# A change to a kernel

A Trainium2 kernel in raw Bass. Each change is traced through the code before it is run; then its result is given, and at the end why.

## The inputs

From the reference program:

~~~python
D_MODEL = 1024
BATCH = 1
SEQ = 512
DEPTH = 1
NSA_HEADS = 8
NSA_KV_GROUPS = 2
NSA_HEAD_DIM = 64
CMP_LEN = 32
CMP_STRIDE = 16
CMP_HIDDEN = 256
SEL_BLOCK = 64
SEL_TOPK = 16
WINDOW = 512
MLA_HEADS = 8
MLA_NOPE = 64
MLA_ROPE = 32
MLA_V = 64
MLA_Q_RANK = 384
MLA_KV_RANK = 256
ROPE_THETA = 10000.0
D_FF = 4 * D_MODEL
Q_BLOCK = 128
EPS = 1e-6
FORCE_BONUS = 1000.0
NSA_HG = NSA_HEADS // NSA_KV_GROUPS
NSA_Q_DIM = NSA_HEADS * NSA_HEAD_DIM
NSA_KV_DIM = NSA_KV_GROUPS * NSA_HEAD_DIM
IN_SPLITS = (NSA_Q_DIM, NSA_KV_DIM, NSA_KV_DIM, NSA_KV_DIM, NSA_KV_DIM, NSA_KV_DIM, NSA_KV_DIM,
             3 * NSA_HEADS, MLA_Q_RANK, MLA_KV_RANK, MLA_ROPE, D_MODEL, D_MODEL)
IN_DIM = sum(IN_SPLITS)
MIX_WIDTH = D_MODEL
M_HEADS = 4
M_HEAD_DIM = (MIX_WIDTH // 2) // M_HEADS
M_WIDTH = M_HEADS * M_HEAD_DIM
CONV_WIDTH = 4
CHUNK = 64
D_HEADS = 4
D_HEAD_DIM = (MIX_WIDTH // 2) // (2 * D_HEADS)
D_WIDTH = D_HEADS * 2 * D_HEAD_DIM
P_HEADS = 8
N_KEYS = 128
P_TOPK = 16
def setup_inputs(seed=0):
    out = dict(first_inputs(seed))
    for name, value in second_inputs(seed + 1).items():
        if name != "x":
            out[name + "_2"] = value
    return out
def setup_inputs(seed=0):
    import zlib
    import numpy as np
    out = dict(_drawn_inputs(seed))
    spreads = {}
    factors = {'b_ada': 3.286,
     'g_mix': 4.855,
     'pe_ck': 8.0,
     'w_ck1': 2.669,
     'pe_cv': 6.224,
     'g_cq': 8.0,
     'g_ckv': 8.0,
     'ada_b_2': 3.416,
     'norm1_g_2': 8.0,
     'conv_b_2': 25.184,
     'mlstm_norm_g_2': 8.0,
     'lambda_q1_2': 3.866,
     'lambda_k1_2': 3.61,
     'lambda_q2_2': 4.738,
     'lambda_k2_2': 4.072,
     'diff_norm_g_2': 8.0,
     'norm2_g_2': 8.0,
     'peer_w_query_2': 3.432,
     'peer_sub_keys_2': 3.425,
     'peer_u_2': 3.867,
     'peer_v_2': 3.453,
     'final_g_2': 8.416}
    for name, (base, spread) in spreads.items():
        noise = np.random.default_rng([zlib.crc32(name.encode()), seed]).standard_normal(out[name].shape)
        drawn = base * np.exp(spread * noise) if base else spread * noise
        out[name] = __import__('jax').numpy.asarray(drawn.astype(out[name].dtype))
    for name, factor in factors.items():
        out[name] = (out[name] * factor).astype(out[name].dtype)
    return out
~~~

## The kernel

This version passes the check below. Parts that the changes do not touch are left out, as marked.

~~~python
from contextlib import ExitStack
import numpy as np
import concourse.bass as bass
from concourse import mybir
ALU = mybir.AluOpType
ACT = mybir.ActivationFunctionType
AXX = mybir.AxisListType.X
F32 = mybir.dt.float32
U32 = mybir.dt.uint32
P = 128
D = 1024
S = 512
T = S // P
KD = D // P
FF = 4 * D
EPS = 1e-6
BIG = 1e30
NH, NG, HG, DH = 8, 2, 4, 64
NC = S // 16 - 1
# ... lines 20 to 23 left out
PH, PK, NKEY = 8, 16, 128
NEXP = NKEY * NKEY
NSLOT = PH * PK
GRP = 8
# ... lines 28 to 62 left out
def build(nc, ap, out):
    with ExitStack() as ctx:
        def sb(name, shape, dt=F32):
            return ctx.enter_context(nc.sbuf_tensor(name, shape, dt))
        def sem(name):
            return ctx.enter_context(nc.semaphore(name))
        PS = ctx.enter_context(nc.psum_tensor("PS", [P, 8, 512], F32))
        ring = [sb(f"ring{i}", [P, BLK]) for i in range(2)]
        xT = sb("xT", [P, KD, S])
        hT = sb("hT", [P, KD, S])
# ... lines 73 to 83 left out
        def area(kib, *dims, parts=P):
            n = int(np.prod(dims))
            o = int(kib * 256)
            assert o + n <= ARENA, (kib, dims)
            a = arena[0:parts, o:o + n]
            if len(dims) == 2:
                return a.rearrange("p (a b) -> p a b", a=dims[0])
            if len(dims) == 3:
                return a.rearrange("p (a b c) -> p a b c", a=dims[0], b=dims[1])
            return a
# ... lines 94 to 96 left out
        def const(name, rows=slice(0, P)):
            return cst[rows, CCOL[name]:CCOL[name] + dict(CONSTS)[name]]
# ... lines 99 to 104 left out
        vm = area(64, T, S)
        alibi = area(72, 8, S)
# ... lines 107 to 117 stand in the diff
        stk = [area(108, 3, S), area(114, 3, S)]
        adaw = [area(32, BLK), area(48, BLK)]
# ... lines 120 to 129 left out
        mv = area(57, T, S)
# ... lines 131 to 134 left out
        abcm = area(99, 4, S)
        catT = hT
# ... lines 137 to 144 stand in the diff
        diag = area(104, GRP, P)
        fgrow = area(108, D)
        eidx = area(112, T, NSLOT).bitcast(U32)
        gate = area(114, T, NSLOT)
        dots = area(116, NSLOT)
# ... lines 150 to 161 stand in the diff
        def small(a, n, rows=slice(0, P)):
            return smalls[rows, a:a + n]
        hid = small(0, 124)
        hb = small(124, 2)
        kcT = small(126, NC)
# ... lines 167 to 173 stand in the diff
        ss4 = small(40, 16)
        dots8 = small(60, 8)
        w8 = small(68, 8)
        idx8 = small(76, 8).bitcast(U32)
# ... lines 178 to 184 left out
        ada_loaded = [sem("ada_loaded0"), sem("ada_loaded1")]
# ... lines 186 to 191 left out
        class Own:
            def __init__(self, eng, s):
                self.eng, self.s, self.n = eng, s, 0
# ... lines 195 to 208 left out
        def tile(i):
            return slice(i * P, (i + 1) * P)
        def bank(b, n=512, rows=slice(0, P)):
            return PS[rows, b, 0:n]
# ... lines 213 to 226 left out
        def norm_pe(pe, name, n):
# ... lines 228 to 230 left out
            for c in range(n):
                pe.wait_ge(nrm_sq, b + c + 1)
                pe.matmul(bank(7), ones[:, :], sq[:, c % 2, :], start=(c == 0), stop=(c == n - 1)).then_inc(nrm_mm, 1)
        def norm_dve(dve, own, name, src, n, dst, gain):
# ... lines 235 to 238 left out
            dve.tensor_scalar(rstd[:, :], bank(7), 1.0 / (n * P), EPS, ALU.mult, ALU.add).then_inc(nrm_ms, 1)
# ... lines 240 to 244 left out
        def ada_sum(dve, own, n, vec):
            dve.wait_ge(ada_loaded[n % 2], 16 * (n // 2 + 1))
# ... lines 247 to 282 left out
        def layer_pe_loop(pe, name, nblk, kc, act_in, n=512):
            per = BLK // kc // P
            with pe.Fori(0, nblk // 2) as i:
                for s in range(2):
                    pe.wait_ge(w_loaded[s], i * 16 + 16 * (BLOCK0[name] // 2 + 1))
                    w = ring[s][:, :].rearrange("p (k m) -> p k m", k=kc)
                    for m in range(per):
                        j = s * per + m
                        pe.wait_ge(evac, i * (2 * per) + EV0[name] + j - 1)
                        for k in range(kc):
                            ins = pe.matmul(bank(j % 2, n), w[:, k, m * P:(m + 1) * P], act_in(k),
# ... lines 294 to 301 stand in the diff
                self.exped = sem(f"{name}_exped")
                self.turned = sem(f"{name}_turned")
                self.copied = sem(f"{name}_copied")
                self.summed = sem(f"{name}_summed")
                self.banks_free = sem(f"{name}_banks_free")
                self.tok_ready = sem(f"{name}_tok_ready")
                self.tok_turned = sem(f"{name}_tok_turned")
                self.tok_out = sem(f"{name}_tok_out")
                self.ms_ready = sem(f"{name}_ms_ready")
# ... lines 311 to 343 stand in the diff
                        if t > 0:
                            pe.wait_ge(self.tok_out, t)
                        for c in range(4):
                            ins = pe.transpose(PS[:, 7, tile(c)], otok[:, tile(c)], ident)
# ... lines 348 to 421 stand in the diff
            for t in range(T):
                def q(h):
                    g = h // HG
# ... lines 425 to 432 stand in the diff
                        own(dve.tensor_scalar(ssf, ssf, -1e20, None, ALU.max))
                        return dve.tensor_tensor(s3, s3, ssf.unsqueeze(2).to_broadcast([P, HG, NC]), ALU.subtract)
                    U.append(dict(
                        tile=t, tcols=512, trows=NC,
                        scores=lambda b, g=g, kc=kc, t=t: [
                            (zT[g * DH:(g + 1) * DH, a, tile(t)], kc, PS[:, b, 32 * a:32 * a + NC]) for a in range(HG)],
                        weigh=weigh,
                        exp=lambda act, b: act.activation(
                            prob[:, b, 0:P].rearrange("p (h j) -> p h j", h=HG)[:, :, 0:NC],
                            sneg[:, b, 0:P].rearrange("p (h j) -> p h j", h=HG)[:, :, 0:NC], ACT.Exp, scale=NSA_SCALE),
# ... lines 443 to 451 stand in the diff
                        g = h // HG
                        r = 24 * (t % 2) + 8 * (br + 1) + h
                        U.append(softmax_unit(
# ... lines 455 to 461 stand in the diff
            for t in range(T):
                for h in range(NH):
                    r = 24 * (t % 2) + h
# ... lines 465 to 471 stand in the diff
            for t in range(T):
                for p in range(2):
                    for h in range(MH):
                        r = 24 * (t % 2) + MH * p + h
                        U.append(softmax_unit(
# ... lines 477 to 483 stand in the diff
            for t in range(T):
                for h in range(MH):
                    n = (t + 1) * P
                    r = 24 * (t % 2) + h
                    def decay(act, b, h=h, t=t):
                        nm = tok8[:, 8 * t + h:8 * t + h + 1]
                        if t > 0:
                            act.activation(sneg[:, b, 0:t * P], abc[:, h, 0:t * P], ACT.Exp, bias=nm)
                        return act.activation(sneg[:, b, tile(t)], abcm[:, h, tile(t)], ACT.Exp, bias=nm)
                    U.append(dict(
# ... lines 494 to 514 stand in the diff
            own(dve.reciprocal(coef, coef))
            own(dve.tensor_tensor(coef, coef, gtok[:, 24 * t:24 * t + 24], ALU.mult))
            own(dve.tensor_tensor(heads(otok, NH), heads(bank(4), NH), per_head(coef[:, 0:8], NH, DH), ALU.mult))
            own(dve.tensor_tensor(heads(otmp, NH), heads(bank(5), NH), per_head(coef[:, 8:16], NH, DH), ALU.mult))
            own(dve.tensor_tensor(otok, otok, otmp, ALU.add))
            ins = dve.tensor_tensor(heads(otmp, NH), heads(bank(6), NH), per_head(coef[:, 16:24], NH, DH), ALU.mult)
            ins.then_inc(nsa.banks_free, 1)
            dve.wait_ge(nsa.banks_free, t + 1)
            dve.tensor_tensor(otok, otok, otmp, ALU.add).then_inc(nsa.tok_ready, 1)
        def mla_finish(dve, own, t):
# ... lines 525 to 528 left out
            ins.then_inc(mla.banks_free, 1)
        def head_ms(dve, own, att):
            own(dve.tensor_tensor(otmp, otok, otok, ALU.mult))
            own(dve.tensor_reduce(ss4[:, 0:4], heads(otmp, MH), AXX, ALU.add))
            dve.tensor_scalar(ss4[:, 0:4], ss4[:, 0:4], 1.0 / P, EPS, ALU.mult, ALU.add).then_inc(att.ms_ready, 1)
        def mls_finish(dve, own, t):
# ... lines 535 to 540 left out
            ins.then_inc(mls.banks_free, 1)
            dve.wait_ge(mls.banks_free, t + 1)
            head_ms(dve, own, mls)
        def dif_finish(dve, own, t):
# ... lines 545 to 549 left out
            ins.then_inc(dif.banks_free, 1)
            dve.wait_ge(dif.banks_free, t + 1)
# ... lines 552 to 567 left out
        nsa.finish_a, nsa.out_act = nsa_finish, onT
        mla.finish_a, mla.out_act = mla_finish, omT
        mla.tok_ready = mla.banks_free
        mls.finish_a, mls.finish_b, mls.root, mls.out_dve = mls_finish, head_norm(mls), ss4[:, 0:4], mls_out
        dif.finish_a, dif.finish_b, dif.root, dif.out_dve = dif_finish, head_norm(dif), ss4[:, 0:4], dif_out
# ... lines 573 to 578 left out
        dot_cp = sem("dots_copied")
        sk_loaded, sk_done = sem("subkeys_loaded"), sem("subkey_scores")
        wexp_ok, diag_ok, pe_used = sem("expert_weights"), sem("diagonals"), sem("slots_used_pe")
# ... lines 582 to 587 left out
        tt_pe, tt_ev = sem("token_turned"), sem("token_copied")
        pk_ev, pk_top = sem("peer_scores_copied"), sem("peer_scores_used")
        pk_mx, pk_ex = sem("peer_gate_max"), sem("peer_gate_exp")
# ... lines 591 to 603 stand in the diff
                src = n if n < BLOCK0["pqb"] else n - 4
                sp.dma_start(ring[n % 2][:, :], ap["wstream"][src]).then_inc(w_loaded[n % 2], 16)
            for t in range(T):
                sp.wait_ge(fin_ok, t + 1)
                sp.dma_start(out[t * P:(t + 1) * P, :], acc[:, 0, :]).then_inc(stored, 16)
            sp.wait_ge(stored, 16 * T)
        @block.tensor
        def _(pe):
# ... lines 612 to 743 left out
                return pe.matmul(o, pqt[:, c, tile(t)], skw[:, c, :], start=True, stop=True)
            def turn(src, t, half, b):
# ... lines 746 to 751 stand in the diff
                    g = BLOCK0["pqa"] + n
                    if m == 0:
                        block_arrived(pe, g)
                        w = ring[g % 2][:, :].rearrange("p (k m) -> p k m", k=KD)
                    chunk_pe(pe, "pqa", j, [w[:, k, tile(m)] for k in range(KD)], [hT[:, k, 0:256] for k in range(KD)], n=256)
                if 3 <= j < 19 and j % 2 == 1:
# ... lines 758 to 767 stand in the diff
                                start=True, stop=True)
            ins.then_inc(g2_pe, 1)
            def scores_of(t):
                pe.wait_ge(pk_ev, PH - 1 + t)
# ... lines 772 to 778 left out
            for t in range(T):
                if t > 0:
                    pe.wait_ge(tile_read, t)
                    if t + 1 < T:
                        for half in range(2):
                            ins = turn(hT, t + 1, half, half)
                        ins.then_inc(tt_pe, 1)
                        pe.wait_ge(tt_ev, 4 + t)
# ... lines 787 to 794 left out
                for r in range(NSLOT // GRP):
                    for q in range(GRP // 2):
                        n = (t * (NSLOT // GRP) + r) * (GRP // 2) + q
                        pe.wait_ge(diag_ok, n + 1)
                        pe.wait_ge(u_land[2 * q + 1], 16 * ((2 * t + 1) * (NSLOT // GRP) + r + 1))
# ... lines 800 to 802 left out
                        ins.then_inc(pe_used, 2)
# ... lines 804 to 809 left out
        def _(act):
# ... lines 811 to 820 left out
            for j in range(18):
                act.wait_ge(mm_done, MM0[n] + j + 1)
                if j < 14:
                    act.activation(zT[:, j, :], bank(j % 2), ACT.Copy).then_inc(evac, 1)
                else:
                    act.activation(vtok[:, j - 14, :], bank(j % 2, 256), ACT.Copy).then_inc(evac, 1)
# ... lines 827 to 835 left out
            for r in range(2):
                act.wait_ge(c_pe, 1 + r)
                act.wait_ge(c_mm, r) if r else None
                for hc in range(2):
                    act.activation(hid[:, hc * 62:(hc + 1) * 62], PS[:, 2 * r + hc, 0:2 * NC], ACT.Silu,
                                   bias=hb[:, hc:hc + 1]).then_inc(c_hid, 1)
# ... lines 842 to 889 left out
            act.activation(grow[32:36, 1, :], grow[32:36, 1, :], ACT.Ln, bias=1.0).then_inc(gr_act, 1)
            act.wait_ge(gr, 1)
            act.activation(grow[0:4, 6, :], grow[0:4, 5, :], ACT.Copy, scale=-1.0).then_inc(gr_act, 1)
            act.activation(grow[0:4, 7, :], grow[0:4, 3, :], ACT.Exp, scale=-1.0).then_inc(gr_act, 1)
            act.wait_ge(gr_pe, 1)
            act.activation(abc, PS[:, 0:4, :], ACT.Copy).then_inc(gr_act, 1)
# ... lines 896 to 898 left out
            act.activation(lamc[:, 2:4], lamc[:, 0:2], ACT.Exp).then_inc(lam_e, 1)
# ... lines 900 to 905 left out
            act.dma_start(fgrow, ap["fgrow"]).then_inc(g2_ev, 16)
# ... lines 907 to 912 stand in the diff
                    act.activation(pqt[:, j, 0:256], bank(j % 2, 256), ACT.Copy).then_inc(evac, 1)
                if j >= 4 and j % 2 == 0:
                    h = (j - 4) // 2
# ... lines 916 to 939 stand in the diff
                    act.activation(h2tok[:, (t + 1) % 2, :].rearrange("p (a n) -> p a n", a=2), PS[:, 0:2, :],
                                   ACT.Copy).then_inc(tt_ev, 1)
                act.wait_ge(dot_cp, NSLOT // GRP * (t + 1) + 1)
                act.activation(dots, dots, ACT.Gelu).then_inc(gl_done, 1)
                act.wait_ge(wexp_ok, t + 1)
                for r in range(NSLOT // GRP):
                    for q in range(GRP // 2):
                        n = (t * (NSLOT // GRP) + r) * (GRP // 2) + q
                        if n >= GRP:
                            act.wait_ge(pe_used, GRP + 2 * (n - GRP + 1))
                        e = r * GRP + 2 * q + 1
                        act.activation(diag[:, n % GRP, :], ident, ACT.Copy, scale=wexp[:, t, e:e + 1]).then_inc(diag_ok, 1)
                    if r == 11 and t < T - 2:
                        copy_scores(t + 2)
                if t < T - 1:
                    act.wait_ge(pk_mx, t + 2)
                    act.activation(gate[:, t + 1, :], gate[:, t + 1, :], ACT.Exp).then_inc(pk_ex, 1)
# ... lines 957 to 959 left out
        def _(dve):
# ... lines 961 to 997 left out
            for r in range(2):
                src = zT[:, 6 + r, :]
                for g in range(NG):
                    dve.tensor_copy(stk[r][0:64, g, :], src[g * DH:(g + 1) * DH, :]).then_inc(c_stk, 1)
                    dve.tensor_copy(stk[r][64:128, g, 0:S - 1], src[g * DH:(g + 1) * DH, 1:S]).then_inc(c_stk, 1)
                own(dve.memset(stk[r][:, 2, :], 0.0))
                dve.tensor_copy(stk[r][:, 2, 0:32:2], prow("pek" if r == 0 else "pev")).then_inc(c_stk, 1)
            for r in range(2):
# ... lines 1006 to 1008 left out
                dve.tensor_copy(hb, PS[:, 2 * r:2 * r + 2, 2 * NC]).then_inc(c_pe, 1)
# ... lines 1010 to 1025 left out
            for j in range(16):
                dve.wait_ge(mm_done, MM0["on"] + j + 1)
                if j < 8:
                    dve.tensor_tensor(yT[:, j, :], gT[:, j, :], bank(j % 2), ALU.mult).then_inc(evac, 1)
# ... lines 1030 to 1052 left out
            with dve.Fori(0, 4) as i:
                for j in range(8):
                    dve.wait_ge(mm_done, i * 8 + (MM0["fc1"] + j + 1))
                    dve.wait_ge(fc_sq, i * 8 + (j + 1))
                    dve.tensor_scalar(rbuf[:, j % 2, :], bank(j % 2), 0.0, None, ALU.max).then_inc(evac, 1)
# ... lines 1058 to 1095 left out
            dve.tensor_tensor(grow[r4, 3, :], grow[r4, 2, :], grow[r4, 5, :], ALU.add).then_inc(gr, 1)
# ... lines 1097 to 1119 left out
            def top16(src, val, idx):
                own(dve.max(val[:, 0:8], src))
                own(dve.max_index(idx[:, 0:8], val[:, 0:8], src))
                own(dve.match_replace(src, val[:, 0:8], src, -3e38))
                own(dve.max(val[:, 8:16], src))
                own(dve.max_index(idx[:, 8:16], val[:, 8:16], src))
            def pick_head(t, h):
# ... lines 1127 to 1155 stand in the diff
            def pick_gates(t):
                g3 = gate[:, t, :].rearrange("p (h k) -> p h k", h=PH)
                dve.wait_ge(pk_ex, t + 1)
                own(dve.tensor_reduce(sm8[:, 0, :], g3, AXX, ALU.add))
# ... lines 1160 to 1188 stand in the diff
                dve.wait_ge(gl_done, t + 1)
                dve.tensor_tensor(wexp[:, t, :], dots, gate[:, t, :], ALU.mult).then_inc(wexp_ok, 1)
                dve.wait_ge(wexp_ok, t + 1)
                vb = base + NI
                for r in range(NI):
                    for q in range(GRP // 2):
                        dve.wait_ge(u_land[2 * q], 16 * (vb + r + 1))
                        dve.wait_ge(u_used, GRP * (vb + 1 + r) + 2 * (q - 1))
                        e = r * GRP + 2 * q
# ... lines 1198 to 1209 stand in the diff
                if t == 0:
                    dve.wait_ge(g2_ev, 17)
# ... lines 1212 to 1218 left out
                dve.tensor_tensor(h0, h0, PS[:, 0:2, :], ALU.add).then_inc(tile_read, 1)
                dve.wait_ge(tile_read, t + 1)
                own(dve.tensor_tensor_reduce(a1, a0, a0, 1.0, 0.0, ALU.mult, ALU.add, ssf[:, 1:2]))
                dve.tensor_scalar(ssf[:, 0:1], ssf[:, 1:2], 1.0 / D, EPS, ALU.mult, ALU.add).then_inc(fin_ms, 1)
# ... lines 1223 to 1227 left out
        def _(pool):
            for n in range(24):
# ... lines 1230 to 1233 left out
                pool.dma_start(adaw[n % 2], ap["ada"][n]).then_inc(ada_loaded[n % 2], 16)
            NI = NSLOT // GRP
# ... lines 1236 to 1253 stand in the diff
                                                    bass.IndirectOffsetOnAxis(ap=idx8[:, j:j + 1], axis=0))\
                                .then_inc(u_land[j], 16)
def lay_out(inp):
# ... lines 1257 to 1279 left out
    mq, mk, mv, mo, mi, mf, dq, dk, dv = np.split(
        w["w_in_2"], np.cumsum([512, 512, 512, 512, 4, 4, 512, 512]).tolist(), axis=1)
    gates = np.concatenate([mi, np.zeros((D, 28), f32), mf, np.zeros((D, 476), f32)], axis=1)
    keys = w["peer_sub_keys_2"].transpose(3, 0, 1, 2).reshape(P, 16 * NKEY)
# ... lines 1284 to 1346 left out
~~~

## The check

Each version is built for the chip and then run in the instruction-level simulator with its race detector on. The run must end, and the outputs must be finite and agree with the reference within bounds. A version can fail by a data race, a semaphore race, a deadlock, NaN or inf, wrong values, a read of memory that it has not written, or a refusal by the build. The simulator fills memory that was never written with NaN and refuses most reads of bytes that still belong to an earlier tile.

## Change 1, to the kernel above

~~~diff
--- before.py
+++ after.py
@@ -107,11 +107,12 @@
         biasc = area(88, T, 8, NC)
         onT = area(92, 4, S)
         omT = area(100, 4, S)
-        sneg = area(108, 2, S)
-        prob = area(112, 2, S)
-        probT = area(116, 2, S)
-        otok = area(120, S)
-        otmp = area(122, S)
+        sneg = area(108, 3, S)
+        prob = area(114, 3, S)
+        otok = area(12, S)
+        otmp = area(14, S)
+        probT1 = area(16, 3, S)
+        probT2 = area(0, 3, S)
         cqT = area(108, 3, S)
         ckvT = area(114, 2, S)
         rt = area(118, 2, S)
@@ -137,8 +138,8 @@
         pqt = area(0, 16, S)
         skw = area(32, 16, NKEY)
         sc = area(40, 16, NKEY)
-        cand = area(48, PH, PK * PK)
-        oneh = area(48, NSLOT, PK)
+        cand = area(48, PK * PK)
+        oneh = area(49, 2, PK, PK)
         h2tok = area(56, 2, D)
         ubuf = area(64, GRP, D)
         acc = area(96, 2, D)
@@ -150,12 +151,13 @@
         wexp = area(117, T, NSLOT)
         tkv = area(119, 16, PK)
         tki = area(120, 16, PK).bitcast(U32)
-        tkf = area(121, 16, PK)
+        tkf = area(121, 2, PK)
         fpos = area(122, NSLOT).bitcast(U32)
-        fpi = area(122.5, NSLOT).bitcast(U32)
-        fpf = area(123, NSLOT)
+        fpi = area(122.5, 2, PK).bitcast(U32)
+        fpf = area(123, 2, PK)
+        exf = area(123.25, PK)
         fval = area(123.5, NSLOT)
-        selv = area(124, 2, NSLOT)
+        selv = area(124, 2, PK)
         sm8 = area(125, 4, PH)
         g2row = sq
         zeros = rstd[:, 0:P]
@@ -167,7 +169,7 @@
         vcm = small(157, 128)
         gtok = small(285, 96)
         rs = small(381, 48)
-        nmx = small(429, 2)
+        nmx = small(456, 3)
         coef = small(431, 24)
         tok8 = small(0, 32)
         lamc = small(32, 8)
@@ -294,8 +296,8 @@
                                             start=(k == 0), stop=(k == kc - 1))
                         ins.then_inc(mm_done, 1)
         class Attention:
-            def __init__(self, name, units, kind, n_tok_cols=512):
-                self.units, self.kind, self.name = units, kind, name
+            def __init__(self, name, units, kind, probT):
+                self.units, self.kind, self.name, self.probT = units, kind, name, probT
                 self.last = [u for u in range(len(units)) if u + 1 == len(units) or units[u + 1]["tile"] != units[u]["tile"]]
                 self.scored = sem(f"{name}_scored")
                 self.weighed = sem(f"{name}_weighed")
@@ -311,33 +313,32 @@
                 self.root_ready = sem(f"{name}_root_ready")
             def pe(self, pe):
                 U = self.units
-                for u in range(len(U) + 7):
+                for u in range(len(U) + 10):
                     if u < len(U):
-                        x = U[u]
                         if u >= 2:
                             pe.wait_ge(self.weighed, u - 1)
-                        for (l, r, o) in x["scores"](u % 2):
+                        for (l, r, o) in U[u]["scores"](u % 2):
                             ins = pe.matmul(o, l, r, start=True, stop=True)
                         ins.then_inc(self.scored, 1)
-                    v = u - 1
+                    v = u - 2
                     if 0 <= v < len(U):
                         pe.wait_ge(self.weighed if self.kind == "mlstm" else self.exped, v + 1)
                         if v >= 2:
                             pe.wait_ge(self.copied, v - 1)
-                        for (o, i, n) in U[v]["turns"](v % 2):
+                        for (o, i, n) in U[v]["turns"](v % 2, v % 3):
                             ins = pe.transpose(o, i, ident[0:n, 0:n])
                         ins.then_inc(self.turned, 1)
-                    v = u - 2
+                    v = u - 4
                     if 0 <= v < len(U):
                         pe.wait_ge(self.copied, v + 1)
                         t = U[v]["tile"]
                         if t > 0 and (v - 1) in self.last:
                             pe.wait_ge(self.banks_free, t)
-                        for (o, pairs) in U[v]["values"](v % 2):
+                        for (o, pairs) in U[v]["values"](v % 3):
                             for a, (l, r) in enumerate(pairs):
                                 ins = pe.matmul(o, l, r, start=(a == 0), stop=(a == len(pairs) - 1))
                         ins.then_inc(self.summed, 1)
-                    v = u - 5
+                    v = u - 8
                     if v in self.last:
                         t = U[v]["tile"]
                         pe.wait_ge(self.tok_ready, t + 1)
@@ -348,74 +349,72 @@
                         ins.then_inc(self.tok_turned, 1)
             def act(self, act):
                 U = self.units
-                for u in range(len(U) + 7):
+                for u in range(len(U) + 10):
                     if u < len(U):
-                        x = U[u]
                         if self.kind == "mlstm":
-                            if u >= 2:
-                                act.wait_ge(self.weighed, u - 1)
+                            if u >= 3:
+                                act.wait_ge(self.weighed, u - 2)
                         else:
                             act.wait_ge(self.weighed, u + 1)
-                            if u >= 2:
-                                act.wait_ge(self.turned, u - 1)
-                        ins = x["exp"](act, u % 2)
-                        ins.then_inc(self.exped, 1)
-                    v = u - 1
+                            if u >= 3:
+                                act.wait_ge(self.turned, u - 2)
+                        U[u]["exp"](act, u % 3).then_inc(self.exped, 1)
+                    v = u - 2
                     if 0 <= v < len(U):
                         act.wait_ge(self.turned, v + 1)
-                        if v >= 2:
-                            act.wait_ge(self.summed, v - 1)
+                        if v >= 3:
+                            act.wait_ge(self.summed, v - 2)
                         n, r = U[v]["tcols"], U[v]["trows"]
-                        act.activation(probT[0:r, v % 2, 0:n], PS[0:r, 2 + v % 2, 0:n], ACT.Copy).then_inc(self.copied, 1)
-                    if u - 3 in self.last and self.root is not None:
-                        t = U[u - 3]["tile"]
+                        act.activation(self.probT[0:r, v % 3, 0:n], PS[0:r, 2 + v % 2, 0:n], ACT.Copy).then_inc(self.copied, 1)
+                    if u - 6 in self.last and self.root is not None:
+                        t = U[u - 6]["tile"]
                         act.wait_ge(self.ms_ready, t + 1)
                         act.activation(self.root, self.root, ACT.Sqrt).then_inc(self.root_ready, 1)
-                    if u - 6 in self.last and self.out_act is not None:
-                        t = U[u - 6]["tile"]
+                    if u - 9 in self.last and self.out_act is not None:
+                        t = U[u - 9]["tile"]
                         act.wait_ge(self.tok_turned, t + 1)
                         act.activation(self.out_act[:, :, tile(t)], bank(7).rearrange("p (c t) -> p c t", c=4),
                                        ACT.Copy).then_inc(self.tok_out, 1)
             def dve(self, dve, own):
                 U = self.units
-                for u in range(len(U) + 7):
+                for u in range(len(U) + 10):
+                    if u - 5 in self.last:
+                        t = U[u - 5]["tile"]
+                        dve.wait_ge(self.summed, u - 4)
+                        if t > 0:
+                            dve.wait_ge(self.tok_turned, t)
+                        self.finish_a(dve, own, t)
                     if u < len(U):
                         dve.wait_ge(self.scored, u + 1)
                         if self.kind == "mlstm":
                             dve.wait_ge(self.exped, u + 1)
-                            if u >= 2:
-                                dve.wait_ge(self.turned, u - 1)
-                        elif u >= 2:
-                            dve.wait_ge(self.exped, u - 1)
-                        U[u]["weigh"](dve, own, u % 2).then_inc(self.weighed, 1)
+                            if u >= 3:
+                                dve.wait_ge(self.turned, u - 2)
+                        elif u >= 3:
+                            dve.wait_ge(self.exped, u - 2)
+                        U[u]["weigh"](dve, own, u % 2, u % 3).then_inc(self.weighed, 1)
                     if 0 <= u - 1 < len(U) and U[u - 1].get("rowsum"):
                         dve.wait_ge(self.exped, u)
-                        U[u - 1]["rowsum"](dve, own, (u - 1) % 2)
-                    if u - 2 in self.last:
-                        t = U[u - 2]["tile"]
-                        dve.wait_ge(self.summed, u - 1)
-                        if t > 0:
-                            dve.wait_ge(self.tok_turned, t)
-                        self.finish_a(dve, own, t)
-                    if u - 4 in self.last and self.finish_b is not None:
-                        t = U[u - 4]["tile"]
+                        U[u - 1]["rowsum"](dve, own, (u - 1) % 3)
+                    if u - 7 in self.last and self.finish_b is not None:
+                        t = U[u - 7]["tile"]
                         dve.wait_ge(self.root_ready, t + 1)
                         self.finish_b(dve, own, t)
-                    if u - 6 in self.last and self.out_dve is not None:
-                        t = U[u - 6]["tile"]
+                    if u - 9 in self.last and self.out_dve is not None:
+                        t = U[u - 9]["tile"]
                         dve.wait_ge(self.tok_turned, t + 1)
                         self.out_dve(dve, own, t).then_inc(self.tok_out, 1)
             root = out_act = finish_b = out_dve = None
-        def softmax_unit(t, q, k, bias, scale, v, o, rsum):
+        def softmax_unit(t, q, k, bias, scale, v, o, rsum, probT):
             n = (t + 1) * P
             return dict(
                 tile=t, tcols=n, trows=P,
                 scores=lambda b: [(q, k, PS[:, b, 0:n])],
-                weigh=lambda dve, own, b: dve.tensor_tensor_reduce(
-                    sneg[:, b, 0:n], PS[:, b, 0:n], bias, -scale, BIG, ALU.add, ALU.min, nmx[:, b:b + 1]),
+                weigh=lambda dve, own, b, m: dve.tensor_tensor_reduce(
+                    sneg[:, m, 0:n], PS[:, b, 0:n], bias, -scale, BIG, ALU.add, ALU.min, nmx[:, m:m + 1]),
                 exp=lambda act, b: act.activation(prob[:, b, 0:n], sneg[:, b, 0:n], ACT.Exp, scale=-1.0,
                                                   bias=nmx[:, b:b + 1], accum_out=rsum),
-                turns=lambda b: [(PS[:, 2 + b, tile(kb)], prob[:, b, tile(kb)], P) for kb in range(t + 1)],
+                turns=lambda b, m: [(PS[:, 2 + b, tile(kb)], prob[:, m, tile(kb)], P) for kb in range(t + 1)],
                 values=lambda b: [(o, [(probT[:, b, tile(kb)], v(kb)) for kb in range(t + 1)])])
         def nsa_units():
             U = []
@@ -425,8 +424,8 @@
                     return zT[g * DH:(g + 1) * DH, h % HG, tile(t)]
                 for g in range(NG):
                     kc = kcT[g * DH:(g + 1) * DH, :]
-                    def weigh(dve, own, b, g=g, t=t):
-                        s3 = sneg[:, b, 0:P].rearrange("p (h j) -> p h j", h=HG)[:, :, 0:NC]
+                    def weigh(dve, own, b, m, g=g, t=t):
+                        s3 = sneg[:, m, 0:P].rearrange("p (h j) -> p h j", h=HG)[:, :, 0:NC]
                         p3 = PS[:, b, 0:P].rearrange("p (h j) -> p h j", h=HG)[:, :, 0:NC]
                         own(dve.tensor_tensor(s3, p3, biasc[:, t, g * HG:(g + 1) * HG, :], ALU.add))
                         own(dve.tensor_reduce(ssf, s3, AXX, ALU.max))
@@ -443,9 +442,9 @@
                         rowsum=lambda dve, own, b, g=g, t=t: own(dve.tensor_reduce(
                             rs[:, 24 * (t % 2) + g * HG:24 * (t % 2) + (g + 1) * HG],
                             prob[:, b, 0:P].rearrange("p (h j) -> p h j", h=HG)[:, :, 0:NC], AXX, ALU.add)),
-                        turns=lambda b: [(PS[0:NC, 2 + b, tile(a)], prob[:, b, 32 * a:32 * a + NC], P) for a in range(HG)],
+                        turns=lambda b, m: [(PS[0:NC, 2 + b, tile(a)], prob[:, m, 32 * a:32 * a + NC], P) for a in range(HG)],
                         values=lambda b, g=g: [(PS[:, 4, (g * HG + a) * DH:(g * HG + a + 1) * DH],
-                                                [(probT[0:NC, b, tile(a)], vcm[0:NC, g * DH:(g + 1) * DH])])
+                                                [(probT1[0:NC, b, tile(a)], vcm[0:NC, g * DH:(g + 1) * DH])])
                                                for a in range(HG)]))
                 for br in range(2):
                     for h in range(NH):
@@ -455,7 +454,7 @@
                             t, q(h), zT[g * DH:(g + 1) * DH, 4 + br, 0:(t + 1) * P],
                             alibi[:, h, (T - 1 - t) * P:S], NSA_SCALE,
                             lambda kb, br=br, g=g: vtok[:, kb, br * P + g * DH:br * P + (g + 1) * DH],
-                            PS[:, 5 + br, h * DH:(h + 1) * DH], rs[:, r:r + 1]))
+                            PS[:, 5 + br, h * DH:(h + 1) * DH], rs[:, r:r + 1], probT1))
             return U
         def mla_units():
             U = []
@@ -465,7 +464,7 @@
                     U.append(softmax_unit(
                         t, qm[0:96, h, tile(t)], km[0:96, h, 0:(t + 1) * P], mask[:, (T - 1 - t) * P:S], MLA_SCALE,
                         lambda kb, h=h: vm[:, kb, h * DH:(h + 1) * DH],
-                        PS[:, 4, h * DH:(h + 1) * DH], rs[:, r:r + 1]))
+                        PS[:, 4, h * DH:(h + 1) * DH], rs[:, r:r + 1], probT1))
             return U
         def diff_units():
             U = []
@@ -477,7 +476,7 @@
                             t, dqk[p * DH:(p + 1) * DH, h, tile(t)], dqk[p * DH:(p + 1) * DH, 4 + h, 0:(t + 1) * P],
                             mask[:, (T - 1 - t) * P:S], NSA_SCALE,
                             lambda kb, h=h: dv[:, kb, tile(h)],
-                            PS[:, 4 + p, tile(h)], rs[:, r:r + 1]))
+                            PS[:, 4 + p, tile(h)], rs[:, r:r + 1], probT2))
             return U
         def mlstm_units():
             U = []
@@ -494,21 +493,21 @@
                         tile=t, tcols=n, trows=P,
                         scores=lambda b, h=h, t=t, n=n: [(qk2[:, h, tile(t)], qk2[:, 4 + h, 0:n], PS[:, b, 0:n])],
                         exp=decay,
-                        weigh=lambda dve, own, b, n=n, r=r: dve.tensor_tensor_reduce(
-                            prob[:, b, 0:n], PS[:, b, 0:n], sneg[:, b, 0:n], float(P) ** -0.5, 0.0,
+                        weigh=lambda dve, own, b, m, n=n, r=r: dve.tensor_tensor_reduce(
+                            prob[:, m, 0:n], PS[:, b, 0:n], sneg[:, m, 0:n], float(P) ** -0.5, 0.0,
                             ALU.mult, ALU.add, rs[:, r:r + 1]),
-                        turns=lambda b, t=t: [(PS[:, 2 + b, tile(kb)], prob[:, b, tile(kb)], P) for kb in range(t + 1)],
+                        turns=lambda b, m, t=t: [(PS[:, 2 + b, tile(kb)], prob[:, m, tile(kb)], P) for kb in range(t + 1)],
                         values=lambda b, h=h, t=t: [(PS[:, 4, tile(h)],
-                                                     [(probT[:, b, tile(kb)], mv[:, kb, tile(h)]) for kb in range(t + 1)])]))
+                                                     [(probT2[:, b, tile(kb)], mv[:, kb, tile(h)]) for kb in range(t + 1)])]))
             return U
         def per_head(a, n, w):
             return a.unsqueeze(2).to_broadcast([P, n, w])
         def heads(a, n):
             return a.rearrange("p (h d) -> p h d", h=n)
-        nsa = Attention("nsa", nsa_units(), "softmax")
-        mla = Attention("mla", mla_units(), "softmax")
-        mls = Attention("mls", mlstm_units(), "mlstm")
-        dif = Attention("dif", diff_units(), "softmax")
+        nsa = Attention("nsa", nsa_units(), "softmax", probT1)
+        mla = Attention("mla", mla_units(), "softmax", probT1)
+        mls = Attention("mls", mlstm_units(), "mlstm", probT2)
+        dif = Attention("dif", diff_units(), "softmax", probT2)
         def nsa_finish(dve, own, t):
             r = rs[:, 24 * (t % 2):24 * (t % 2) + 24]
             own(dve.tensor_scalar(coef, r, 1e-30, None, ALU.max))
@@ -591,13 +590,14 @@
         u_land = [sem(f"landed{j}") for j in range(GRP)]
         u_used = sem("slots_used")
         idx_cp, pool_step = sem("idx_copied"), sem("pool_step")
-        top_done = sem("top_done")
+        top_done, experts_ok = sem("top_done"), sem("experts_ok")
         gl_done, fin_ms, fin_rt, fin_ok = (sem(n) for n in (
             "gelu_done", "final_ms", "final_root", "final_ready"))
         g2_pe, g2_ev = sem("g2_pe"), sem("g2_ev")
         block = ctx.enter_context(nc.Block())
         @block.sync
         def _(sp):
+            sp.wait_ge(ada_loaded[0], 32)
             for n in range(NBLK):
                 if n >= 2:
                     sp.wait_ge(mm_done, MM_THROUGH[n - 2])
@@ -746,6 +746,12 @@
                 for c in range(4):
                     ins = pe.transpose(PS[:, b, tile(c)], src[:, 4 * half + c, tile(t)], ident)
                 return ins
+            def turn_h2(b):
+                if b >= 2:
+                    pe.wait_ge(tt_ev, b - 1)
+                turn(hT, b // 2, b % 2, 6 + b % 2).then_inc(tt_pe, 1)
+            turn_h2(0)
+            turn_h2(1)
             for j in range(20):
                 n, m = j // 4, j % 4
                 if j < 16:
@@ -758,10 +764,8 @@
                     pe.wait_ge(evac, EV0["pqa"] + j - 1)
                     sub_scores(0, j - 3)
                     sub_scores(0, j - 2).then_inc(sk_done, 1)
-            for b in range(4):
-                if b >= 2:
-                    pe.wait_ge(tt_ev, b - 1)
-                turn(hT, b // 2, b % 2, 6 + b % 2).then_inc(tt_pe, 1)
+            turn_h2(2)
+            turn_h2(3)
             pe.wait_ge(tt_ev, 4)
             for k in range(KD):
                 ins = pe.matmul(PS[:, 6 + k // 4, tile(k % 4)], modc2[:, 40 + k:41 + k].to_broadcast([P, P]), ident,
@@ -907,6 +911,11 @@
             fence(act, "act")
             norm_act(act, "n2", lambda c: xT[:, c, :], KD, lambda c: hT[:, c, :], lambda c: modc2[:, 24 + c:25 + c])
             fence(act, "act")
+            def copy_h2(b):
+                act.wait_ge(tt_pe, b + 1)
+                act.activation(h2tok[:, b // 2, (b % 2) * 512:(b % 2 + 1) * 512], bank(6 + b % 2), ACT.Copy).then_inc(tt_ev, 1)
+            copy_h2(0)
+            copy_h2(1)
             for j in range(20):
                 if j < 16:
                     act.wait_ge(mm_done, MM0["pqa"] + j + 1)
@@ -916,24 +925,23 @@
                     act.wait_ge(sk_done, h + 1)
                     act.activation(sc[:, 2 * h:2 * h + 2, :].rearrange("p a n -> p (a n)"),
                                    PS[:, 2 + h % 4, (h // 4) * 256:(h // 4 + 1) * 256], ACT.Copy).then_inc(pk_ev, 1)
-            for b in range(4):
-                act.wait_ge(tt_pe, b + 1)
-                act.activation(h2tok[:, b // 2, (b % 2) * 512:(b % 2 + 1) * 512], bank(6 + b % 2), ACT.Copy).then_inc(tt_ev, 1)
+            copy_h2(2)
+            copy_h2(3)
             act.wait_ge(g2_pe, 1)
             act.activation(g2row[:, :, :], PS[:, 6:8, :], ACT.Copy).then_inc(g2_ev, 1)
-            act.wait_ge(pk_mx, 1)
-            act.activation(gate[:, 0, :], gate[:, 0, :], ACT.Exp).then_inc(pk_ex, 1)
             def copy_scores(t):
                 act.wait_ge(sk_done, PH + t)
                 act.wait_ge(pk_top, t)
                 act.activation(sc.rearrange("p (a b c) n -> p b a (c n)", a=2, b=4),
                                PS[:, 2:6, :].rearrange("p b (a n) -> p b a n", a=2), ACT.Copy).then_inc(pk_ev, 1)
-            copy_scores(1)
             with act.Fori(0, 2) as i:
                 for j in range(8):
                     act.wait_ge(mm_done, i * 8 + (MM0["pqb"] + j + 1))
                     act.activation(pqt[:, bass.ds(i * 8 + j, 1), 256:512].rearrange("p a n -> p (a n)"), bank(j % 2, 256),
                                    ACT.Copy).then_inc(evac, 1)
+            copy_scores(1)
+            act.wait_ge(pk_mx, 1)
+            act.activation(gate[:, 0, :], gate[:, 0, :], ACT.Exp).then_inc(pk_ex, 1)
             for t in range(T):
                 if 0 < t < T - 1:
                     act.wait_ge(tt_pe, 4 + t)
@@ -1127,29 +1135,28 @@
                 dve.wait_ge(pk_ev, h + 1 if t == 0 else PH + t)
                 for c in (2 * h, 2 * h + 1):
                     top16(sc[:, c, :], tkv[:, c, :], tki[:, c, :])
-                own(dve.tensor_tensor(cand[:, h, :].rearrange("p (a b) -> p a b", a=PK),
+                own(dve.tensor_tensor(cand.rearrange("p (a b) -> p a b", a=PK),
                                       tkv[:, 2 * h, :].unsqueeze(2).to_broadcast([P, PK, PK]),
                                       tkv[:, 2 * h + 1, :].unsqueeze(1).to_broadcast([P, PK, PK]), ALU.add))
-                top16(cand[:, h, :], fval[:, PK * h:PK * h + PK], fpos[:, PK * h:PK * h + PK])
-            def pick_half(t, half):
-                if half == 0:
-                    dve.tensor_copy(tkf, tki).then_inc(pk_top, 1)
-                    dve.wait_ge(pk_top, t + 1)
-                    own(dve.tensor_scalar(fpi, fpos, 4, None, ALU.logical_shift_right))
-                else:
-                    own(dve.tensor_scalar(fpi, fpos, 15, None, ALU.bitwise_and))
+                if h == PH - 1:
+                    dve.sem_inc(pk_top, 1)
+                top16(cand, fval[:, PK * h:PK * h + PK], fpos[:, PK * h:PK * h + PK])
+            def pick_experts(t, h):
+                s16 = slice(PK * h, PK * h + PK)
+                own(dve.tensor_scalar(fpi[:, 0, :], fpos[:, s16], 4, None, ALU.logical_shift_right))
+                own(dve.tensor_scalar(fpi[:, 1, :], fpos[:, s16], 15, None, ALU.bitwise_and))
                 own(dve.tensor_copy(fpf, fpi))
-                own(dve.tensor_tensor(oneh, fpf.unsqueeze(2).to_broadcast([P, NSLOT, PK]),
-                                      const("iota").unsqueeze(1).to_broadcast([P, NSLOT, PK]), ALU.is_equal))
-                keys = tkf.rearrange("p (h a) k -> p h a k", a=2)[:, :, half, :]
-                for h in range(PH):
-                    own(dve.tensor_tensor(oneh[:, PK * h:PK * h + PK, :], oneh[:, PK * h:PK * h + PK, :],
-                                          keys[:, h, :].unsqueeze(1).to_broadcast([P, PK, PK]), ALU.mult))
-                own(dve.tensor_reduce(selv[:, half, :], oneh, AXX, ALU.add))
-            def pick_experts(t):
-                own(dve.scalar_tensor_tensor(out=fpf, in0=selv[:, 0, :], scalar=float(NKEY), in1=selv[:, 1, :],
+                own(dve.tensor_copy(tkf, tki[:, 2 * h:2 * h + 2, :]))
+                own(dve.tensor_tensor(oneh, fpf.unsqueeze(3).to_broadcast([P, 2, PK, PK]),
+                                      const("iota").unsqueeze(1).unsqueeze(1).to_broadcast([P, 2, PK, PK]), ALU.is_equal))
+                own(dve.tensor_tensor(oneh, oneh, tkf.unsqueeze(2).to_broadcast([P, 2, PK, PK]), ALU.mult))
+                own(dve.tensor_reduce(selv, oneh, AXX, ALU.add))
+                own(dve.scalar_tensor_tensor(out=exf, in0=selv[:, 0, :], scalar=float(NKEY), in1=selv[:, 1, :],
                                              op0=ALU.mult, op1=ALU.add))
-                own(dve.tensor_copy(eidx[:, t, :], fpf))
+                own_ins = dve.tensor_copy(eidx[:, t, s16], exf)
+                own_ins.then_inc(experts_ok, 1)
+                dve.wait_ge(experts_ok, PH * t + h + 1)
+            def gate_scores(t):
                 f3 = fval.rearrange("p (h k) -> p h k", h=PH)
                 g3 = gate[:, t, :].rearrange("p (h k) -> p h k", h=PH)
                 dve.tensor_tensor(g3, f3, f3[:, :, 0:1].to_broadcast([P, PH, PK]), ALU.subtract).then_inc(pk_mx, 1)
@@ -1160,29 +1167,38 @@
                 own(dve.reciprocal(sm8[:, 1, :], sm8[:, 0, :]))
                 dve.tensor_tensor(g3, g3, sm8[:, 1, :].unsqueeze(2).to_broadcast([P, PH, PK]), ALU.mult).then_inc(top_done, 1)
                 dve.wait_ge(top_done, t + 1)
-            for h in range(PH):
-                pick_head(0, h)
-            pick_half(0, 0)
-            pick_half(0, 1)
-            pick_experts(0)
-            pick_gates(0)
             NI = NSLOT // GRP
-            side = {0: (0,), 2: (1,), 4: (2,), 5: (3,), 6: (4,), 7: (5,), 8: (6,), 9: (7,)}
+            side = {0: 0, 2: 1, 4: 2, 6: 3, 8: 4, 10: 5, 12: 6, 13: 7}
             dve.sem_inc(u_used, GRP)
             dve.sem_inc(pe_used, GRP)
             dve.sem_inc(dot_cp, 1)
+            def dot_round(t, i):
+                base = 2 * t * NI
+                for j in range(GRP):
+                    dve.wait_ge(u_land[j], i * 16 + 16 * (base + 1))
+                    if j == 0:
+                        dve.wait_ge(dot_cp, i + (NI * t + 1))
+                    dve.tensor_tensor_reduce(ubuf[:, j, :], ubuf[:, j, :], h2tok[:, t % 2, :], 1.0, 0.0,
+                                             ALU.mult, ALU.add, dots8[:, j:j + 1]).then_inc(u_used, 1)
+                dve.wait_ge(u_used, i * GRP + GRP * (base + 2))
+                dve.tensor_copy(dots[:, bass.ds(i * GRP, GRP)], dots8).then_inc(dot_cp, 1)
             for t in range(T):
                 base = 2 * t * NI
                 dve.wait_ge(tt_ev, 4 if t < 2 else 3 + t)
-                with dve.Fori(0, NI) as i:
-                    for j in range(GRP):
-                        dve.wait_ge(u_land[j], i * 16 + 16 * (base + 1))
-                        if j == 0:
-                            dve.wait_ge(dot_cp, i + (NI * t + 1))
-                        dve.tensor_tensor_reduce(ubuf[:, j, :], ubuf[:, j, :], h2tok[:, t % 2, :], 1.0, 0.0,
-                                                 ALU.mult, ALU.add, dots8[:, j:j + 1]).then_inc(u_used, 1)
-                    dve.wait_ge(u_used, i * GRP + GRP * (base + 2))
-                    dve.tensor_copy(dots[:, bass.ds(i * GRP, GRP)], dots8).then_inc(dot_cp, 1)
+                if t == 0:
+                    for h in range(PH + 1):
+                        if h < PH:
+                            pick_head(0, h)
+                            pick_experts(0, h)
+                        if h == PH - 1:
+                            gate_scores(0)
+                        if h > 0:
+                            dot_round(0, 2 * h - 2)
+                            dot_round(0, 2 * h - 1)
+                    pick_gates(0)
+                else:
+                    with dve.Fori(0, NI) as i:
+                        dot_round(t, i)
                 if t > 0:
                     dve.wait_ge(stored, 16 * t)
                 own(dve.memset(acc, 0.0))
@@ -1198,12 +1214,11 @@
                         dve.scalar_tensor_tensor(out=acc[:, q % 2, :], in0=ubuf[:, 2 * q, :], scalar=wexp[:, t, e:e + 1],
                                                  in1=acc[:, q % 2, :], op0=ALU.mult, op1=ALU.add).then_inc(u_used, 2)
                     if t < T - 1:
-                        for h in side.get(r, ()):
-                            pick_head(t + 1, h)
-                        if r in (10, 12):
-                            pick_half(t + 1, (r - 10) // 2)
-                        if r == 13:
-                            pick_experts(t + 1)
+                        if r in side:
+                            pick_head(t + 1, side[r])
+                            pick_experts(t + 1, side[r])
+                        if r == 14:
+                            gate_scores(t + 1)
                         if r == 15:
                             pick_gates(t + 1)
                 dve.wait_ge(u_used, GRP * (vb + NI + 1))
@@ -1236,18 +1251,22 @@
             for ph in range(2 * T):
                 t, table = ph // 2, ap["peer_u"] if ph % 2 == 0 else ap["peer_v"]
                 if ph % 2 == 0:
-                    pool.wait_ge(top_done, t + 1)
                     pool.wait_ge(pe_used, GRP * (t * NI + 1))
-                with pool.Fori(0, NI) as i:
-                    for half in range(2):
-                        a, b = half * GRP // 2, (half + 1) * GRP // 2
+                with pool.Fori(0, PH) as i:
+                    if ph % 2 == 0:
+                        pool.wait_ge(experts_ok, i + (PH * t + 1))
+                        pool.sem_inc(pool_step, 1)
+                    for quarter in range(4):
+                        rnd, a = quarter // 2, quarter % 2 * (GRP // 2)
+                        b = a + GRP // 2
                         if ph % 2 == 1:
-                            pool.wait_ge(pe_used, i * GRP + (GRP * NI * t + b))
+                            pool.wait_ge(pe_used, i * (2 * GRP) + (GRP * (NI * t + rnd) + b))
                             pool.sem_inc(pool_step, 1)
-                        pool.wait_ge(u_used, i * GRP + (GRP * NI * ph + b))
+                        pool.wait_ge(u_used, i * (2 * GRP) + (GRP * (NI * ph + rnd) + b))
                         pool.sem_inc(pool_step, 1)
-                        pool.tensor_copy(idx8[:, a:b], eidx[:, t, bass.ds(i * GRP + a, b - a)]).then_inc(idx_cp, 1)
-                        pool.wait_ge(idx_cp, i * 2 + (2 * NI * ph + half + 1))
+                        pool.tensor_copy(idx8[:, a:b], eidx[:, t, bass.ds(i * (2 * GRP) + (rnd * GRP + a), b - a)])\
+                            .then_inc(idx_cp, 1)
+                        pool.wait_ge(idx_cp, i * 4 + (2 * NI * ph + quarter + 1))
                         pool.sem_inc(pool_step, 1)
                         for j in range(a, b):
                             pool.indirect_dma_start(ubuf[:, j, :], None, table,
~~~

### Trace

1. The hunks in order.
- Arena: `sneg`, `prob` become three slots at 108 and 114. `otok`/`otmp` move to 12 and 14, and `probT1` is at 16, `probT2` at 0.
- Peer scratch: `cand` 48, `oneh` 49, `tkf` 121, `fpi`, `fpf`, `selv` shrink to per-head size, and `exf` is new.
- `nmx` moves to smalls 456..458.
- `Attention` pe/act/dve: deeper skew, mod-3 slots, `probT` argument. Unit lambdas take `b, m`.
- New semaphore `experts_ok`; SP first waits `ada_loaded[0]` at 32.
- PE and ACT: `turn_h2`/`copy_h2` 0 and 1 are hoisted above the 20-step loop. `copy_scores(1)` and the gate exp move below the pqb loop.
- DVE: `pick_half` is gone, `pk_top` is raised in `pick_head` at h=7, `pick_experts` now works per head, and `gate_scores` is new. `side` now ends at r=12 and 13, and t=0 interleaves dot rounds.
- Pool: waits `experts_ok` per head and runs four quarters per trip over `PH` trips.

2. Sizes. `sneg` is 3*512*4 = 6 KiB, 108..114; `prob` is 114..120. `probT1` is 16..22, `otmp` 14..16, `otok` 12..14, `probT2` 0..6, with no mutual overlap. `oneh` is 2*16*16*4 = 2 KiB, 49..51, after `cand` 48..49. `fpf` ends at 123.125, `exf` starts at 123.25, and `fval` is 123.5..124. What lives at 0..22 during attention, and the width of `smalls`, stand in left-out lines.

3. Does the three-slot rotation hold? At u=3 `weigh` rewrites `sneg` slot 0 after `wait_ge(self.exped, 1)`, so exp 0 is done. ACT's exp 3 rewrites `prob` slot 0 after `turned` 1. Its copy v=3 rewrites `probT` slot 0 after `summed` 1. Banks stay mod 2: scores u waits `weighed` u-1, and turns v waits `copied` v-1. For NSA, `rowsum` of unit 0 runs on DVE at iteration 1, before weigh 3, which exp 3 awaits. The rotation is ordered.

4. Can the deeper finish steps lock? Take mLSTM, four units a tile, last unit 3. `finish_a(0)` is at DVE iteration 8, awaiting `summed` 4. PE gives that at its iteration 7, which needs `weighed` 6, reached by DVE iteration 5, and `copied` 4, from ACT iteration 5. ACT's root is at 9, `finish_b` at 10, the PE turn at 11, `out_dve` at 12. `finish_a(1)` at 12 awaits `tok_turned` 1 from PE iteration 11, whose scores need `weighed` 10, given at DVE iteration 9. `rs` for tile 2 is first rewritten by weigh 8, after `finish_a(0)` at the top of iteration 8. No cycle there.

5. SP's new wait: `ada_loaded[0]` reaches 32 when adaptive block 2 lands. The printed loop body gives the Pool DMA; the slot wait before it is left out. Nothing printed makes the adaptive sums depend on `ring`.

6. Hoisted turns. `turn_h2(0)` and `(1)` write banks 6 and 7, `(2)` waits `tt_ev` 1 and `(3)` waits 2; the g2 matmul waits 4. Inside the 20-step loop the printed banks are 0..5. PE's wait for `hT` is in left-out lines.

7. `pick_experts` shapes. `fpf` [P,2,16] and iota both broadcast to [P,2,16,16]: three free dims, fitting the three 3-D patterns that the Trainium skill's page on DVE operands and state gives tensor_tensor. Half 0 uses `tki[2h]` with position >> 4, half 1 uses `tki[2h+1]` with & 15, and `exf` = 128*first + second. The values are right.

8. Startup at t=0. DVE raises `u_used` and `pe_used` by 8 and `dot_cp` by 1, picks head 0 and raises `experts_ok` to 1. Pool trip 0, rnd 0 needs `u_used` 4 and 8: met. rnd 1 needs 12 and 16, given by `dot_round(0, 0)` at h=1. The last pair is rounds 14 and 15 at h=8. `idx_cp` counts 4 a trip, 32 a phase, matching `2 * NI * ph`. ACT's `copy_scores(1)` waits `pk_top` 1 from `pick_head(0, 7)`, then its exp feeds `pick_gates(0)`. No cycle.

9. Value phase, t=0. `pk_top` formerly rose for tile 1 in `pick_half(1, 0)` at r=10. Now it rises in `pick_head(1, 7)`, and `side` puts head 7 at r=13, after that round's q loop. Who awaits it? ACT, unchanged: `if r == 11 and t < T - 2: copy_scores(t + 2)`, which is `act.wait_ge(pk_top, 2)`. ACT therefore stops after the diagonals of r=11, with `diag_ok` = 12*4 = 48.

10. Can DVE reach the end of r=13 with ACT stopped?
- PE at r=12, q=0 has n=48 and needs `diag_ok` 49. It stops; `pe_used` is 8 (seed) + 12 rounds*8 = 104.
- Pool, round 13 is i=6, rnd=1, first quarter b=4: `pe_used` >= 96 + 8*(0+1) + 4 = 108. It stops before gathering slots 0..3 of round 13.
- DVE at r=13, q=0 awaits `u_land[0]` at 16*(16+13+1) = 480; only round 12's landing, 464, has come. It stops before `pick_head(1, 7)`.
- `pk_top` stays 1, so ACT never resumes.

11. Is there an escape? Round 12 on Pool (i=6, rnd=0) needs 100 and 104 in `pe_used`, so it is issued and DVE can finish r=12, picking only `side[12]` = head 6. ACT cannot pass its wait: the Trainium skill's PSUM page calls the ScalarE queue strict FIFO, and the later diagonals follow the wait in the stream. The only printed increments of `pk_top` are one per tile at h=7, and those of `pe_used` are the seed of 8 and PE's 2 per odd slot. The old placement at r=10 needed only `pe_used` up to 88, from rounds 0..9, whose diagonals ACT had issued before its r=11 wait. That closed the former version and leaves the new one open.

12. Remaining places: `gate_scores(t+1)` at r=14 and `pick_gates` at r=15 would be consistent with the exp after ACT's loop. The `sc` reads are all finished before `sem_inc(pk_top)`, so the increment itself is sound.

13. Ranking. The attention rotation and the gathers close on printed waits; unseen overlays of 0..22 and `nmx` are only possible faults. The four-way cycle ACT `pk_top` → DVE `u_land[0]` → Pool `pe_used` 108 → PE `diag_ok` 49 → ACT is certain on every schedule at t=0. The forecast is a deadlock in the first value phase.

Verdict before the run: it deadlocks (chance of passing: 4 in 100).

### Result

The version deadlocked.

~~~text
DeadlockException: Deadlock detected!
simulate(): machine quiescent with 17 timeline(s) still parked — deadlock:
  core 0 I-11856: parked on SemWait { wait: SyncWait { sync_type: semaphore, id: 185, ant_name: Some("slots_used_pe"), wait_mode: sem_ge_reg, wait_value: None, wait_reg: Some("Pool_tmp_11853") }, receive_overhead_ns: 8 }
  core 0 I-152: parked on SemWait { wait: SyncWait { sync_type: semaphore, id: 217, ant_name: Some("final_ready"), wait_mode: sem_ge_imm, wait_value: Some(1), wait_reg: None }, receive_overhead_ns: 0 }
  core 0 I-3760: parked on SemWait { wait: SyncWait { sync_type: semaphore, id: 184, ant_name: Some("diagonals"), wait_mode: sem_ge_imm, wait_value: Some(49), wait_reg: None }, receive_overhead_ns: 12 }
  core 0 I-6417: parked on SemWait { wait: SyncWait { sync_type: semaphore, id: 198, ant_name: Some("peer_scores_used"), wait_mode: sem_ge_imm, wait_value: Some(2), wait_reg: None }, receive_overhead_ns: 8 }
[cut]
~~~

## Trying a fix

Steps 9 to 11 found it: `peer_scores_used` parks at 2, `diagonals` at 49, and the Pool wait on `slots_used_pe` completes the chain. The repair must let ACT issue round 13's diagonals before awaiting head 7. Moving ACT's copy keeps the new `side` schedule.

~~~diff
--- before.py
+++ after.py
@@ -958,5 +958,5 @@
                         e = r * GRP + 2 * q + 1
                         act.activation(diag[:, n % GRP, :], ident, ACT.Copy, scale=wexp[:, t, e:e + 1]).then_inc(diag_ok, 1)
-                    if r == 11 and t < T - 2:
+                    if r == 13 and t < T - 2:
                         copy_scores(t + 2)
                 if t < T - 1:
~~~

DVE's value round 13 needs PE's rounds 0 to 12 for its slots, and ACT now issues diagonals through round 13 before it awaits `pk_top`. DVE then reaches head 7 and raises it. The copied scores are first picked in the next tile, so the later copy has time. A PE wait on `pk_ev` in left-out lines between the rounds is unlikely. The main risk is a fault in later tiles or in an overlay that the deadlock hid. Chance of passing: 84 in 100.

The patched version passed the check.

The run confirms that the cycle is gone and that no fault hid behind it in the simulator; the patched version was not run on a chip. The patch cures the fault, giving up only the copy's earlier place. "must let ACT issue round 13's diagonals" asks too much: round 12's suffice. Picking heads 6 and 7 at r=11 and r=12 is another, untested place. The forecast's word on PE's `pk_ev` guessed at left-out lines.

## Why change 1 failed

The deciding rule comes from the code: a wait must not precede, on its in-order stream, work on which its increment depends. Before the change the increment rose at r=10, which needed only diagonals that ACT had issued ahead of its wait. The Trainium skill's page on debugging hangs names unsatisfiable semaphore waits as a cause, so a chip would hang too (not run).

The trace in hindsight. The forecast of a deadlock was right, and steps 9 to 11 decided it. The arena overlay at 0..22 and the place of `nmx` in step 2, the slot wait before the adaptive DMA in step 5 and PE's wait for `hT` in step 6 rested on left-out lines. The patched version differs only in the round of the copy and passes, which settles those doubts for the simulator only.

To carry over. When a software-pipelined loop moves a semaphore increment to a later round, check every wait on it in the other engines' round schedules, and count whether the rounds before the increment need work queued behind that wait.
